# A change to a kernel

A Trainium2 kernel in Tile for eight cores. Each change is traced through the code before it is run; then its result is given, and at the end why.

## The inputs

From the reference program:

~~~python
D_MODEL = 2048
BATCH = 1
SEQ = 512
DEPTH = 1
N_HEADS_A = 8
HEAD_DIM_A = 128
D_A = N_HEADS_A * HEAD_DIM_A
MOBA_BLOCK = 256
MOBA_TOPK = 3
Q_CHUNK = 32
N_BUCKETS = 32
MAX_DISTANCE = 128
N_HEADS_B = 8
QK_DIM_B = 128
V_DIM_B = 128
D_B_QK = N_HEADS_B * QK_DIM_B
D_B = N_HEADS_B * V_DIM_B
RET_CHUNK = 128
ROT_BASE = 10000.0
D_PLE = 256
EPS = 1e-6
SPLIT_SIZES = (D_A, D_A, D_A, D_A, D_B_QK, D_B_QK, D_B, D_B, D_MODEL, D_MODEL)
D_IN = sum(SPLIT_SIZES)
kernel_name = 'hybrid_moba_retention_gated_block'
_drawn_inputs = setup_float32
def setup_float32(seed: int = 0) -> dict:
    key = jax.random.key(0)
    ks = jax.random.split(key, 13)
    f32 = jnp.float32
    nrm = lambda k, shape, s: jax.random.normal(k, shape, f32) * s
    return {
        'x': nrm(ks[0], (BATCH, SEQ, D_MODEL), 1.0),
        'p': nrm(ks[1], (DEPTH, BATCH, SEQ, D_PLE), 1.0),
        'g_mix': 1.0 + nrm(ks[2], (DEPTH, D_MODEL), 0.02),
        'w_in': nrm(ks[3], (DEPTH, D_MODEL, D_IN), D_MODEL ** -0.5),
        'w_a': nrm(ks[4], (DEPTH, D_A, D_MODEL), D_A ** -0.5),
        'w_b': nrm(ks[5], (DEPTH, D_B, D_MODEL), D_B ** -0.5),
        'w_out': nrm(ks[6], (DEPTH, D_MODEL, D_MODEL), D_MODEL ** -0.5),
        'g_ple': 1.0 + nrm(ks[7], (DEPTH, D_MODEL), 0.02),
        'w_ple_gate': nrm(ks[8], (DEPTH, D_MODEL, D_MODEL), D_MODEL ** -0.5),
        'w_ple_proj': nrm(ks[9], (DEPTH, D_PLE, D_MODEL), D_PLE ** -0.5),
        'rel_bias': nrm(ks[10], (N_BUCKETS, N_HEADS_A), 0.5),
        'g_final': 1.0 + nrm(ks[11], (D_MODEL,), 0.02),
    }
def setup_float32(seed=0):
    import zlib
    import numpy as np
    out = dict(_drawn_inputs(seed))
    spreads = {}
    factors = {'g_mix': 4.705, 'g_ple': 8.0, 'rel_bias': 3.112, 'g_final': 2.905}
    for name, (base, spread) in spreads.items():
        noise = np.random.default_rng([zlib.crc32(name.encode()), seed]).standard_normal(out[name].shape)
        drawn = base * np.exp(spread * noise) if base else spread * noise
        out[name] = __import__('jax').numpy.asarray(drawn.astype(out[name].dtype))
    for name, factor in factors.items():
        out[name] = (out[name] * factor).astype(out[name].dtype)
    return out
def setup_inputs():
    return {k: jnp.asarray(v).astype(jnp.bfloat16) for k, v in setup_float32(0).items()}
~~~

## The kernel

This version passes the check below. Parts that the changes do not touch are left out, as marked.

~~~python
import math
import ml_dtypes
import numpy as np
from concourse import bass, mybir
BF = mybir.dt.bfloat16
F32 = mybir.dt.float32
AF = mybir.ActivationFunctionType
ALU = mybir.AluOpType
AX = mybir.AxisListType
EIGHT = ("core_a", "core_b", "hbm")
S = 512
D = 2048
H = 8
EPS = 1e-6
MASKED = -3.0e38
def input_shard_spec():
    return {
        "x": (None, None, EIGHT),
        "g_mix": (None, EIGHT),
# ... lines 20 to 24 left out
        "rel_bias": (None, EIGHT),
        "g_ple": (None, EIGHT),
        "g_final": (EIGHT,),
    }
def _t5_bucket(n):
    nf = np.maximum(n, 1).astype(np.float32)
    large = 16 + (np.log(nf / np.float32(16)) / np.float32(math.log(8.0)) * np.float32(16)).astype(np.int32)
    return np.where(n < 16, n, np.minimum(large, 31))
def _tables():
    bf = ml_dtypes.bfloat16
    ident = np.eye(128, dtype=np.float32)
    perm = np.zeros((128, 128), np.float32)
    for i in range(64):
        perm[2 * i + 1, 2 * i] = -1.0
        perm[2 * i, 2 * i + 1] = 1.0
    theta = (1.0 / (10000.0 ** np.linspace(0.0, 1.0, 64, dtype=np.float32))).astype(np.float32)
    ang = (np.arange(S, dtype=np.float32)[:, None] * theta[None, :]).astype(np.float64)
    cos = np.repeat(np.cos(ang).T, 2, axis=0)
    sin = np.repeat(np.sin(ang).T, 2, axis=0)
    lg = np.log(1.0 - 2.0 ** (-5.0 - np.arange(H)))
    diff = np.arange(S)[None, :] - np.arange(128)[:, None]
    dec = np.where(diff >= 0, np.exp(np.maximum(diff, 0)[None] * lg[:, None, None]), 0.0) * 128 ** -0.5
    dist = 511 - np.arange(640)
    hot = np.zeros((32, 640), np.float32)
    for u in range(512):
        hot[_t5_bucket(np.array(dist[u]))[()], u] = 1.0
    neg = np.where(dist >= 0, 0.0, MASKED).astype(np.float32)[None, :]
    return dict(
        ident=ident.astype(bf),
        flip=ident[::-1].copy().astype(bf),
        perm=perm.astype(bf),
        cos=cos.astype(bf),
        sin=sin.astype(bf),
        dec=dec.astype(bf),
        hot=hot.astype(bf),
        neg=neg.astype(bf),
    )
def kernel(tc, ins, outs):
    nc = tc.nc
    tab = {k: nc.inline_tensor(v, name="tab_" + k) for k, v in _tables().items()}
    with (
        tc.tile_pool(name="sb", bufs=1) as sb,
        tc.tile_pool(name="wk", bufs=2) as wk,
        tc.tile_pool(name="ps", bufs=1, space=bass.MemoryType.PSUM) as ps,
# ... lines 69 to 81 stand in the diff
        _Body(tc, ins, outs[0], tab, sb, wk, ps, sh).run()
class _Body:
    def __init__(self, tc, ins, out, tab, sb, wk, ps, sh):
        self.tc, self.ins, self.out, self.tab = tc, ins, out, tab
        self.sb, self.wk, self.ps, self.sh = sb, wk, ps, sh
    def run(self):
        tc, nc, ins, out, tab = self.tc, self.tc.nc, self.ins, self.out, self.tab
        sb, wk, ps, sh = self.sb, self.wk, self.ps, self.sh
        V, A, G, T = nc.vector, nc.scalar, nc.gpsimd, nc.tensor
        w_in = ins["w_in"]
        HALF = [slice(0, 256), slice(256, 512)]
        def mm_tile(name):
            return ps.tile([128, 512], F32, name=name, tag="mm", bufs=5)
        def tp_tile(name):
            return ps.tile([128, 1024], BF, name=name, tag="tp", bufs=2)
        def o_tile(name):
            return ps.tile([128, 512], F32, name=name, tag="o", bufs=1)
        def f512(name, n=512):
            return wk.tile([128, n], F32, name=name, tag="f512", bufs=4)
# ... lines 101 to 115 stand in the diff
            src = w_in[0, :, bass.ds(pid * 256 + 8192, 256)].rearrange("(r j p) c -> j p r c", j=2, p=128)
            eng.dma_start(out=w_ga[j][:], in_=src[j])
        def load_w(name, col, width):
            t = sb.tile([128, 16, width], BF, name=name, tag=name)
            nc.sync.dma_start(
                out=t[:], in_=w_in[0, :, bass.ds(pid * width + col, width)].rearrange("(k p) c -> p k c", p=128)
            )
            return t
        def load_c(name, tag, src):
            t = sb.tile([128, 8, 256], BF, name=name, tag=tag)
            nc.sync.dma_start(out=t[:], in_=src.rearrange("(k p) c -> p k c", p=128))
            return t
        load_ga(0, nc.sync)
        hot = sb.tile([32, 640], BF, name="hot")
        nc.sync.dma_start(out=hot[:], in_=tab["hot"][:, :])
        relb = sb.tile([32, 1], BF, name="relb")
        nc.sync.dma_start(out=relb[:], in_=ins["rel_bias"][:, :])
        neg = sb.tile([1, 640], BF, name="neg")
        nc.sync.dma_start(out=neg[:], in_=tab["neg"][:, :])
        flip = sb.tile([128, 128], BF, name="flip")
        nc.sync.dma_start(out=flip[:], in_=tab["flip"][:, :])
        perm = sb.tile([128, 128], BF, name="perm")
        nc.sync.dma_start(out=perm[:], in_=tab["perm"][:, :])
        gplr = sb.tile([2, 128], BF, name="gplr")
        nc.sync.dma_start(out=gplr[:], in_=ins["g_ple"][0, :].rearrange("(k p) -> k p", p=128))
        load_ga(1, nc.sync)
        warm = sb.tile([128, 256], BF, name="warm")
        G.memset(warm[:], 0.0)
        ones_b = sb.tile([128, 128], BF, name="ones_b")
        G.memset(ones_b[:], 1.0)
        wact = sb.tile([128, 4], F32, name="wact")
# ... lines 147 to 161 stand in the diff
            def parted(pattern):
                sem = free.pop(0)
                sent = []
                def send(dst, src):
                    sent.append((dst, cc.remote_dma_broadcast_einops(dst, src, remote_sem=sem, repeat=pattern)))
                def wait():
                    cc.wait_inc(sem, sum(n for _, n in sent), acquire=[d for d, _ in sent])
                return send, wait
            def gather(dst, src, pattern="R p c -> S p R c"):
                send, wait = parted(pattern)
                send(dst, src)
                wait()
            p_warm = o_tile("p_warm")
            def warm_up(n):
                for _ in range(n):
# ... lines 177 to 188 stand in the diff
                pts.append(pt)
                for j in range(2):
                    for t in range(2):
                        T.transpose(
                            pt[:, j * 256 + t * 128 : j * 256 + t * 128 + 128],
# ... lines 194 to 212 stand in the diff
            p_b2 = mm_tile("p_b2")
            T.matmul(p_b2[0:1, 0:128], relb[:], hot[:, 512:640], start=True, stop=True)
            bvec = sb.tile([1, 640], BF, name="bvec")
            V.tensor_tensor(bvec[:, 0:512], p_b[0:1, :], neg[:, 0:512], ALU.add)
            V.tensor_tensor(bvec[:, 512:640], p_b2[0:1, 0:128], neg[:, 512:640], ALU.add)
            bflip = sb.tile([128, 512], BF, name="bflip")
# ... lines 219 to 227 stand in the diff
            sin = sb.tile([128, S], BF, name="sin")
            nc.sync.dma_start(out=sin[:], in_=tab["sin"][:, :])
            w_kb = load_w("w_kb", 5120, 128)
            w_zb = load_w("w_zb", 7168, 128)
            w_v = sb.tile([128, 16, 2, 128], BF, name="w_v", tag="w_v")
            for j, col in enumerate((2048, 6144)):
                nc.sync.dma_start(
                    out=w_v[:, :, j, :],
                    in_=w_in[0, :, bass.ds(pid * 128 + col, 128)].rearrange("(k p) c -> p k c", p=128),
                )
            dec = sb.tile([128, S], BF, name="dec")
            nc.sync.dma_start(out=dec[:], in_=tab["dec"][bass.ds(pid, 1), :, :].rearrange("o p c -> (o p) c"))
            p_sb = sb.tile([128, 4, 256], BF, name="p_sb")
            nc.sync.dma_start(out=p_sb[:], in_=ins["p"][0, 0, :, :].rearrange("(t p) c -> p t c", p=128))
            wp = sb.tile([128, 2, 256], BF, name="wp")
            nc.sync.dma_start(out=wp[:], in_=ins["w_ple_proj"][0, :, :].rearrange("(k p) c -> p k c", p=128))
            gfin = sb.tile([128, 256], BF, name="gfin")
            nc.sync.dma_start(out=gfin[:], in_=ins["g_final"][None, :].to_broadcast([128, 256]))
            w_za = load_w("w_za", 3072, 128)
            w_gb = load_w("w_gb", 10240, 256)
            p_ga = [[mm_tile("p_ga00"), mm_tile("p_ga01")], [mm_tile("p_ga10"), mm_tile("p_ga11")]]
            def ga_mm(i, h):
                for r in range(8):
                    for j in range(2):
# ... lines 252 to 258 stand in the diff
            ga_mm(0, 0)
# ... lines 260 to 273 stand in the diff
            p_R = o_tile("p_R")
            for i in range(2):
                T.matmul(
                    p_R[:], ones_b[:], diag[:, i].rearrange("p t c -> p (t c)"), start=(i == 0), stop=(i == 1)
                )
            R = sb.tile([128, S], F32, name="R")
            V.tensor_copy(R[:], p_R[:])
            Rq = sb.tile([128, S], F32, name="Rq")
            A.mul(Rq[:], R[:], 128 ** -0.5)
            t_g = [sb.tile([128, 2, S], BF, name=f"t_g{i}") for i in range(2)]
            def sig(dst, p, r):
                g = f512("gtmp", r.shape[-1])
                V.tensor_tensor(g[:], p, r, ALU.mult)
                A.activation(dst, g[:], AF.Tanh, scale=0.5)
            ga_mm(1, 1)
            for h in range(2):
                for j in range(2):
                    sig(t_g[0][:, j, HALF[h]], p_ga[h][j][:, 0:256], R[:, HALF[h]])
            def proj(w, name, lo=0):
                p = mm_tile(name)
                for k in range(16):
                    T.matmul(p[:], w[:, k, lo : lo + 128], xT(k), start=(k == 0), stop=(k == 15))
                return p
            def split(p, scale, name):
                f = f512(name + "_f")
                V.tensor_tensor(f[:], p[:], scale[:], ALU.mult)
                hi = sb.tile([128, S], BF, name=name + "_hi")
                A.copy(hi[:], f[:])
                lo = sb.tile([128, S], BF, name=name + "_lo")
                V.tensor_tensor(lo[:], f[:], hi[:], ALU.subtract)
                return hi, lo
            qa_hi, qa_lo = split(proj(w_qa, "p_qa"), Rq, "qa")
            ka_hi, ka_lo = split(proj(w_ka, "p_ka"), R, "ka")
            p_qb = proj(w_qb, "p_qb")
            qb = sb.tile([128, S], BF, name="qb", tag="qb")
            V.tensor_tensor(qb[:], p_qb[:], R[:], ALU.mult)
            p_bias = o_tile("p_bias")
            T.matmul(p_bias[:], flip[:], bflip[:], start=True, stop=True)
            bias = sb.tile([128, 512], F32, name="bias", tag="x_sb")
            A.copy(bias[:], p_bias[:])
            pe, sm = [None] * 4, [None] * 4
            def soft_in(t):
                n = 128 * (t + 1)
                p = mm_tile(f"p_s{t}")
                qs = slice(t * 128, t * 128 + 128)
                T.matmul(p[:, 0:n], qa_hi[:, qs], ka_hi[:, 0:n], start=True, stop=False)
                T.matmul(p[:, 0:n], qa_hi[:, qs], ka_lo[:, 0:n], start=False, stop=False)
                T.matmul(p[:, 0:n], qa_lo[:, qs], ka_hi[:, 0:n], start=False, stop=True)
                s = f512("s_sb")
                V.tensor_tensor(s[:, 0:n], p[:, 0:n], bias[:, 384 - 128 * t : 512], ALU.add)
                nmx = sb.tile([128, 1], F32, name=f"nmx{t}")
                V.tensor_reduce(nmx[:], s[:, 0:n], AX.X, ALU.max, negate=True)
                pe[t] = b512(f"pe{t}", [128, 512])
                sm[t] = sb.tile([128, 1], F32, name=f"sm{t}")
                A.activation(pe[t][:, 0:n], s[:, 0:n], AF.Exp, bias=nmx[:], accum_out=sm[t][:])
            pn = [sb.tile([128, 512], BF, name=f"pn{t}", tag=f"pn{t}") for t in range(4)]
            pT_a = [sb.tile([128, 4, 128], BF, name=f"pT_a{t}") for t in range(4)]
            def soft_out(t):
                n = 128 * (t + 1)
                rs = sb.tile([128, 1], F32, name=f"rs{t}")
                V.reciprocal(rs[:], sm[t][:])
                V.tensor_scalar(pn[t][:, 0:n], pe[t][:, 0:n], rs[:], None, ALU.mult)
            def trans_a(t):
                pt = tp_tile(f"ptp{t}")
                for j in range(t + 1):
                    T.transpose(pt[:, j * 128 : j * 128 + 128], pn[t][:, j * 128 : j * 128 + 128], ident[:])
                A.copy(pT_a[t][:, 0 : t + 1, :].rearrange("p j c -> p (j c)"), pt[:, 0 : 128 * (t + 1)])
            def rotate(q, name):
                t1 = b512("rt1", [128, S])
                V.tensor_tensor(t1[:], q[:], cos[:], ALU.mult)
                pp = o_tile("pp_" + name)
                T.matmul(pp[:], perm[:], q[:], start=True, stop=True)
                t2 = b512("rt2", [128, S])
                V.tensor_tensor(t2[:], pp[:], sin[:], ALU.mult)
                r = sb.tile([128, S], BF, name=name)
                V.tensor_tensor(r[:], t1[:], t2[:], ALU.add)
                return r
            soft_in(0)
            soft_in(1)
            p_kb = proj(w_kb, "p_kb")
            soft_out(0)
            soft_out(1)
            qbT = rotate(qb, "qbT")
            soft_in(2)
            soft_in(3)
            trans_a(0)
            trans_a(1)
            kb = sb.tile([128, S], BF, name="kb", tag="kb")
            V.tensor_tensor(kb[:], p_kb[:], R[:], ALU.mult)
            wa = load_c("wa", "w_ga0", ins["w_a"][0, :, :])
            wb = load_c("wb", "w_ga1", ins["w_b"][0, :, :])
            w_o = [
                load_c(f"w_o{i}", t, ins["w_out"][0, 1024 * i : 1024 * i + 1024, :])
                for i, t in enumerate(("w_qa", "w_ka"))
            ]
            p_zb = proj(w_zb, "p_zb")
            soft_out(2)
            soft_out(3)
# ... lines 372 to 386 stand in the diff
            def proj_v(t):
                p = mm_tile(f"p_v{t}")
# ... lines 389 to 395 stand in the diff
                    )
                A.activation(v_sb[t][:].rearrange("p j c -> p (j c)"), p[:, 0:256], AF.Copy, scale=r1[:, t : t + 1])
            pT_b = [sb.tile([128, 512], BF, name=f"pT_b{j}", tag=f"pT_b{j}") for j in range(4)]
            def scores_b(j):
                n = 512 - 128 * j
                p = mm_tile(f"p_sb{j}")
# ... lines 402 to 415 stand in the diff
                    T.transpose(
                        ptp[:, k * 512 + t * 128 : k * 512 + t * 128 + 128],
                        p_sb[:, t, k * 128 : k * 128 + 128],
                        ident[:],
                    )
            A.copy(pT[:].rearrange("p k c -> p (k c)"), ptp[:])
            gpl = sb.tile([128, 2], F32, name="gpl")
            ptg = tp_tile("ptg")
            T.transpose(ptg[:, 0:2], gplr[:], ident[0:2, 0:2])
            V.tensor_scalar(gpl[:], ptg[:, 0:2], 0.5 * D ** 0.5, None, ALU.mult)
            proj_v(3)
            w_g = sb.tile([128, 16, 256], BF, name="w_g", tag="w_v")
            nc.sync.dma_start(out=w_g[:], in_=ins["w_ple_gate"][0, :, :].rearrange("(k p) c -> p k c", p=128))
            pw = sb.tile([128, 4, 256], F32, name="pw", tag="w_qb")
            def pw_tile(t):
                p = mm_tile(f"p_pw{t}")
                for k in range(2):
                    T.matmul(
# ... lines 434 to 442 stand in the diff
                    T.matmul(
                        p_ob[:, t * 128 : t * 128 + 128],
                        pT_b[j][:, t * 128 : t * 128 + 128],
                        v_sb[j][:, 1, :],
                        start=(j == 0),
                        stop=(j == t),
                    )
            sso = sb.tile([128, 4], F32, name="sso")
            for t in range(4):
                junk = wk.tile([128, 128], BF, name="junko", tag="junko")
                A.activation(junk[:], p_ob[:, t * 128 : t * 128 + 128], AF.Square, accum_out=sso[:, t : t + 1])
            ro = sb.tile([128, 4], F32, name="ro")
            sso2 = sb.tile([128, 4], F32, name="sso2")
            V.tensor_scalar(sso2[:], sso[:], 128 * EPS, None, ALU.add)
            G.tensor_tensor(ro[:], sso2[:], mhalf[:], ALU.pow)
            on = sb.tile([128, 4, 128], BF, name="on")
            for t in range(4):
                V.tensor_scalar(on[:, t, :], p_ob[:, t * 128 : t * 128 + 128], ro[:, t : t + 1], None, ALU.mult)
            p_ya = o_tile("p_ya")
            for t in range(4):
                for j in range(t + 1):
                    T.matmul(
                        p_ya[:, t * 128 : t * 128 + 128],
                        v_sb[j][:, 0, :],
                        pT_a[t][:, j, :],
# ... lines 468 to 608 stand in the diff
                V.scalar_tensor_tensor(fs[:, 0:n], x3[:], D ** 0.5, gfin[:, lo:hi], ALU.mult, ALU.mult)
                send(dst.bitcast(U16), fs[:].bitcast(U16))
            p_gt = [None] * 4
            def gate_in(t):
                p_gt[t] = mm_tile(f"p_gt{t}")
                gate_mm(t, p_gt[t], 0, 256)
            def gate_end(t):
                gate_out(t, p_gt[t], 0, 256, sh["f"][t][:, 0:8, :], gather)
            r3 = [sb.tile([128, 1], F32, name=f"r3{t}") for t in range(4)]
            def rms3(t):
                f = sh["f"][t]
                sr = sb.tile([128, 1], F32, name=f"fsr{t}")
                if t < 3:
                    V.tensor_reduce(sr[:], f[:, :, 256:258].bitcast(F32).rearrange("p r c -> p (r c)"), AX.X, ALU.add)
                else:
                    V.tensor_reduce(
                        sr[:], f[:, :, :, 128:130].bitcast(F32).rearrange("p j r c -> p j (r c)"), AX.XY, ALU.add
                    )
# ... lines 627 to 684 stand in the diff
            final(3)
~~~

## The check

Each version is built for the chip and then run in the instruction-level simulator with its race detector on. The run must end, and the outputs must be finite and agree with the reference within bounds. A version can fail by a data race, a semaphore race, a deadlock, NaN or inf, wrong values, a read of memory that it has not written, or a refusal by the build. The simulator fills memory that was never written with NaN and refuses most reads of bytes that still belong to an earlier tile. Tile gives a tile its slot at its first write; tiles of one tag take their slots in the order in which the code first writes them, while other ready work may be reordered; a deadlock over slots is found when the kernel is built. The race detector takes semaphore waits and drains, with what follows from them, as order. Queue order serves between TensorE's matmuls and transposes, except in the row-tile case below; on another engine it does not order a compute instruction's write after an earlier compute instruction's read, whatever the distance. It also counts as data races, when nothing orders them, two engines on one PSUM bank and 32-partition quadrant, reads included; two matmuls from different row tiles of one tiling mode into one bank and quadrant; and two Pool instructions in which different Q7 cores both read or both write the same 16 partitions, the cores being counted from each operand's start partition. A wait on an engine's compute instruction covers its earlier compute instructions. Most reads of SBUF or PSUM bytes last written under another tensor's name are refused, padding included.

## Change 1, to the kernel above

~~~diff
--- before.py
+++ after.py
@@ -69,13 +69,12 @@
         tc.manual_schedule(),
     ):
         sh = dict(
-            xT=[sb.tile([128, 8, S], BF, name=f"xT{j}") for j in range(2)],
-            ssq=[sb.tile([128, 9, 4], F32, name="ssq_all")],
+            xT=[sb.tile([128, 8, S], BF, name="xT0"), sb.tile([128, 8, 8 + S], BF, name="xT1")],
             ya=[sb.tile([128, 8, S], BF, name="ya_all")],
             yb=[sb.tile([128, 8, S], BF, name="yb_all")],
-            m=[sb.tile([128, 8, 256], BF, name=f"m_all{i}") for i in range(4)],
-            x2=[sb.tile([128, 8, 256], BF, name=f"x_all{i}") for i in range(4)],
-            s2=[sb.tile([128, 9, 2], F32, name=f"s_all{h}") for h in range(2)],
+            m=[sb.tile([128, 2, 8, 128], BF, name=f"m_all{t}") for t in range(4)],
+            x2=[sb.tile([128, 2, 8, 128], BF, name=f"x_all{t}") for t in range(4)],
+            s2=[sb.tile([128, 9], F32, name=f"s_all{t}") for t in range(4)],
             f=[sb.tile([128, 9, 258], BF, name=f"f_all{t}") for t in range(3)]
             + [sb.tile([128, 2, 9, 130], BF, name="f_all3")],
         )
@@ -101,15 +100,16 @@
         def b512(name, shape, dt=BF):
             return wk.tile(shape, dt, name=name, tag="b512", bufs=6)
         x_sb = sb.tile([128, 4, 256], BF, name="x_sb", tag="x_sb")
+        gmr = sb.tile([2, 128], BF, name="gmr")
         for h in range(2):
             A.dma_start(
                 out=x_sb[:, 2 * h : 2 * h + 2, :],
                 in_=ins["x"][0, HALF[h], :].rearrange("(t p) c -> p t c", p=128),
             )
+            if h == 0:
+                A.dma_start(out=gmr[:], in_=ins["g_mix"][0, :].rearrange("(k p) -> k p", p=128))
         ident = sb.tile([128, 128], BF, name="ident")
         nc.sync.dma_start(out=ident[:], in_=tab["ident"][:, :])
-        gmr = sb.tile([2, 128], BF, name="gmr")
-        A.dma_start(out=gmr[:], in_=ins["g_mix"][0, :].rearrange("(k p) -> k p", p=128))
         pid = nc.sync.partition_id()
         w_ga = [sb.tile([128, 8, 256], BF, name=f"w_ga{j}", tag=f"w_ga{j}") for j in range(2)]
         def load_ga(j, eng):
@@ -147,15 +147,14 @@
         A.activation(wact[:], warm[:, 0:4], AF.Tanh)
         mhalf = sb.tile([128, 4], F32, name="mhalf")
         V.memset(mhalf[:], -0.5)
-        V.memset(sh["ssq"][0][:, 8, :], D * EPS)
-        for h in range(2):
-            V.memset(sh["s2"][h][:, 8, :], D * EPS)
+        for t in range(4):
+            V.memset(sh["s2"][t][:, 8:9], D * EPS)
         for t in range(3):
             V.memset(sh["f"][t][:, 8, 256:258].bitcast(F32), D * EPS)
         V.memset(sh["f"][3][:, 0, 8, 128:130].bitcast(F32), D * EPS)
         V.memset(sh["f"][3][:, 1, 8, 128:130].bitcast(F32), 0.0)
         cc_ctx = tc.collective(
-            replica_groups=[list(range(8))], shared_outs=[t[:] for ts in sh.values() for t in ts], sems=19
+            replica_groups=[list(range(8))], shared_outs=[t[:] for ts in sh.values() for t in ts], sems=22
         )
         with cc_ctx as cc:
             free = list(cc.sems)
@@ -177,12 +176,10 @@
                     T.matmul(p_warm[:, 0:256], warm[:, 0:128], warm[:], start=True, stop=True)
             warm_up(9)
             gm = sb.tile([128, 2], F32, name="gm")
-            pg = tp_tile("pgm")
-            T.transpose(pg[:, 0:2], gmr[:], ident[0:2, 0:2])
-            V.tensor_scalar(gm[:], pg[:, 0:2], D ** 0.5, None, ALU.mult)
-            xs_own = sb.tile([128, 2, S], BF, name="xs_own", tag="xs_own")
+            U16 = mybir.dt.uint16
+            xs0 = sb.tile([128, S], BF, name="xs0")
+            xs1 = sb.tile([128, 8 + S], BF, name="xs1")
             xoT = sb.tile([128, 2, S], BF, name="xoT")
-            ssq = sb.tile([128, 4], F32, name="ssq")
             pts = []
             for h in range(2):
                 pt = tp_tile(f"pt{h}")
@@ -194,19 +191,26 @@
                             x_sb[:, 2 * h + t, j * 128 : j * 128 + 128],
                             ident[:],
                         )
-                V.tensor_scalar(xs_own[:, 0, HALF[h]], pt[:, 0:256], gm[:, 0:1], None, ALU.mult)
-                gather(sh["xT"][0][:, :, HALF[h]], xs_own[:, 0, HALF[h]])
-                for t in range(2):
+                if h == 0:
+                    pg = ps.tile([128, 1024], BF, name="pgm", tag="mm", bufs=5)
+                    T.transpose(pg[:, 0:2], gmr[:], ident[0:2, 0:2])
+                    V.tensor_scalar(gm[:], pg[:, 0:2], D ** 0.5, None, ALU.mult)
+                V.tensor_scalar(xs0[:, HALF[h]], pt[:, 0:256], gm[:, 0:1], None, ALU.mult)
+                gather(sh["xT"][0][:, :, HALF[h]], xs0[:, HALF[h]])
+                for t in range(2 * h, 2 * h + 2):
                     junk = b512("junk", [128, 256])
-                    A.activation(junk[:], x_sb[:, 2 * h + t, :], AF.Square, accum_out=ssq[:, 2 * h + t : 2 * h + t + 1])
-            gather(sh["ssq"][0][:, 0:8, :], ssq[:])
+                    A.activation(
+                        junk[:], x_sb[:, t, :], AF.Square, accum_out=xs1[:, 2 * t : 2 * t + 2].bitcast(F32)
+                    )
+            A.copy(xoT[:, :, HALF[0]], pts[0][:, 0:512].rearrange("p (j c) -> p j c", j=2))
             for h in range(2):
-                A.activation(xs_own[:, 1, HALF[h]], pts[h][:, 256:512], AF.Copy, scale=gm[:, 1:2])
-                gather(sh["xT"][1][:, :, HALF[h]], xs_own[:, 1, HALF[h]])
-            for h in range(2):
-                A.copy(xoT[:, :, HALF[h]], pts[h][:, 0:512].rearrange("p (j c) -> p j c", j=2))
-            def xT(k):
-                return sh["xT"][k % 2][:, k // 2, :]
+                lo, hi = (0, 264) if h == 0 else (264, 520)
+                A.activation(xs1[:, 8 + h * 256 : 264 + h * 256], pts[h][:, 256:512], AF.Copy, scale=gm[:, 1:2])
+                gather(sh["xT"][1][:, :, lo:hi].bitcast(U16), xs1[:, lo:hi].bitcast(U16))
+            A.copy(xoT[:, :, HALF[1]], pts[1][:, 0:512].rearrange("p (j c) -> p j c", j=2))
+            def xT(k, lo=0, hi=S):
+                o = 8 * (k % 2)
+                return sh["xT"][k % 2][:, k // 2, o + lo : o + hi]
             warm_up(8)
             p_b = mm_tile("p_b")
             T.matmul(p_b[0:1, :], relb[:], hot[:, 0:512], start=True, stop=True)
@@ -219,9 +223,9 @@
             src = bvec[0:1, 0:512]
             src = bass.AP(tensor=src.tensor, offset=src.offset, ap=[list(src.ap[0]), [1, 128], [1, 512]])
             warm_up(4)
+            nc.sync.dma_start(out=bflip[:], in_=src)
             w_qa = load_w("w_qa", 0, 128)
             w_ka = load_w("w_ka", 1024, 128)
-            nc.sync.dma_start(out=bflip[:], in_=src)
             w_qb = load_w("w_qb", 4096, 128)
             cos = sb.tile([128, S], BF, name="cos")
             nc.sync.dma_start(out=cos[:], in_=tab["cos"][:, :])
@@ -252,7 +256,7 @@
                         T.matmul(
                             p_ga[h][j][:, 0:256],
                             w_ga[i][:, r, j * 128 : j * 128 + 128],
-                            sh["xT"][i][:, r, HALF[h]],
+                            xT(2 * r + i, h * 256, h * 256 + 256),
                             start=(i == 0 and r == 0),
                             stop=(i == 1 and r == 7),
                         )
@@ -260,14 +264,16 @@
             ga_mm(0, 1)
             ga_mm(1, 0)
             ms = sb.tile([128, 4], F32, name="ms")
-            V.tensor_reduce(ms[:], sh["ssq"][0][:].rearrange("p r t -> p t r"), AX.X, ALU.add)
+            V.tensor_reduce(ms[:], sh["xT"][1][:, :, 0:8].bitcast(F32).rearrange("p r t -> p t r"), AX.X, ALU.add)
+            ms2 = sb.tile([128, 4], F32, name="ms2")
+            V.tensor_scalar(ms2[:], ms[:], D * EPS, None, ALU.add)
             r1 = sb.tile([128, 4], F32, name="r1")
-            G.tensor_tensor(r1[:], ms[:], mhalf[:], ALU.pow)
+            G.tensor_tensor(r1[:], ms2[:], mhalf[:], ALU.pow)
             r1h = sb.tile([128, 4], BF, name="r1h")
             V.tensor_copy(r1h[:], r1[:])
             r1l = sb.tile([128, 4], F32, name="r1l")
             V.tensor_tensor(r1l[:], r1[:], r1h[:], ALU.subtract)
-            diag = sb.tile([128, 2, 4, 128], BF, name="diag")
+            diag = sb.tile([128, 2, 4, 128], BF, name="diag", tag="diag")
             for t in range(4):
                 V.tensor_scalar(diag[:, 0, t, :], ident[:], r1[:, t : t + 1], None, ALU.mult)
                 V.tensor_scalar(diag[:, 1, t, :], ident[:], r1l[:, t : t + 1], None, ALU.mult)
@@ -372,15 +378,13 @@
             kbT = rotate(kb, "kbT")
             trans_a(2)
             trans_a(3)
-            zs = [sb.tile([128, S], BF, name=f"zs{i}") for i in range(2)]
+            zs_b = sb.tile([128, S], BF, name="zs_b")
             def silu_in(p, sl):
                 z = f512("ztmp", sl.stop - sl.start)
                 V.tensor_tensor(z[:], p[:, sl], R[:, sl], ALU.mult)
                 th = f512("zth", sl.stop - sl.start)
                 A.activation(th[:], z[:], AF.Tanh, scale=0.5)
                 return z, th
-            def silu_out(i, sl, z, th):
-                V.scalar_tensor_tensor(zs[i][:, sl], th[:], 1.0, z[:], ALU.add, ALU.mult)
             ALL = slice(0, 512)
             zb = silu_in(p_zb, ALL)
             v_sb = [sb.tile([128, 2, 128], BF, name=f"v_sb{t}") for t in range(4)]
@@ -389,7 +393,7 @@
                 for k in range(16):
                     T.matmul(
                         p[:, 0:256],
-                        xT(k)[:, t * 128 : t * 128 + 128],
+                        xT(k, t * 128, t * 128 + 128),
                         w_v[:, k, :, :].rearrange("p j c -> p (j c)"),
                         start=(k == 0),
                         stop=(k == 15),
@@ -402,14 +406,14 @@
                 T.matmul(p[:, 0:n], kbT[:, j * 128 : j * 128 + 128], qbT[:, j * 128 : 512], start=True, stop=True)
                 V.tensor_tensor(pT_b[j][:, 128 * j : 512], p[:, 0:n], dec[:, 0:n], ALU.mult)
             proj_v(0)
-            silu_out(1, ALL, *zb)
+            V.scalar_tensor_tensor(zs_b[:], zb[1][:], 1.0, zb[0][:], ALU.add, ALU.mult)
             proj_v(1)
             scores_b(0)
             scores_b(1)
             proj_v(2)
             scores_b(2)
             scores_b(3)
-            pT = sb.tile([128, 2, S], BF, name="pT", tag="xs_own")
+            pT = sb.tile([128, 2, S], BF, name="pT", tag="diag")
             ptp = tp_tile("ptp_p")
             for k in range(2):
                 for t in range(4):
@@ -434,9 +438,6 @@
                         p[:, 0:256], pT[:, k, t * 128 : t * 128 + 128], wp[:, k, :], start=(k == 0), stop=(k == 1)
                     )
                 A.mul(pw[:, t, :], p[:, 0:256], 0.5)
-            p_za = mm_tile("p_za")
-            for k in range(4):
-                T.matmul(p_za[:], w_za[:, k, :], xT(k), start=(k == 0), stop=False)
             p_ob = mm_tile("p_ob")
             for t in range(4):
                 for j in range(t + 1):
@@ -468,141 +469,119 @@
                         start=(j == 0),
                         stop=(j == t),
                     )
-            for k in range(4, 14):
-                T.matmul(p_za[:], w_za[:, k, :], xT(k), start=False, stop=False)
-            pob = tp_tile("pob")
-            for t in range(4):
-                T.transpose(pob[:, t * 128 : t * 128 + 128], on[:, t, :], ident[:])
-            for k in range(14, 16):
-                T.matmul(p_za[:], w_za[:, k, :], xT(k), start=False, stop=(k == 15))
+            p_za = mm_tile("p_za")
+            for k in range(16):
+                T.matmul(p_za[:], w_za[:, k, :], xT(k), start=(k == 0), stop=(k == 15))
+                if k == 11:
+                    pob = tp_tile("pob")
+                    for t in range(4):
+                        T.transpose(pob[:, t * 128 : t * 128 + 128], on[:, t, :], ident[:])
             y = [sb.tile([128, S], BF, name=f"y{i}", tag=("qb", "kb")[i]) for i in range(2)]
             ysend = [parted("R p c -> S p R c") for _ in range(2)]
-            def y_out(i, p, c, h):
-                V.scalar_tensor_tensor(y[i][:, HALF[h]], p[:, HALF[h]], c, zs[i][:, HALF[h]], ALU.mult, ALU.mult)
-                ysend[h][0](sh[("ya", "yb")[i]][0][:, :, HALF[h]], y[i][:, HALF[h]])
-            y_out(1, pob, 0.5 * 128 ** 0.5, 0)
-            y_out(1, pob, 0.5 * 128 ** 0.5, 1)
-            za = [silu_in(p_za, HALF[h]) for h in range(2)]
             for h in range(2):
-                silu_out(0, HALF[h], *za[h])
-                y_out(0, p_ya, 0.5, h)
+                V.scalar_tensor_tensor(
+                    y[1][:, HALF[h]], pob[:, HALF[h]], 0.5 * 128 ** 0.5, zs_b[:, HALF[h]], ALU.mult, ALU.mult
+                )
+                ysend[h][0](sh["yb"][0][:, :, HALF[h]], y[1][:, HALF[h]])
+            for h in range(2):
+                z, th = silu_in(p_za, HALF[h])
+                zy = f512("zy", 256)
+                V.scalar_tensor_tensor(zy[:], z[:], 0.5, p_ya[:, HALF[h]], ALU.mult, ALU.mult)
+                V.scalar_tensor_tensor(y[0][:, HALF[h]], th[:], 1.0, zy[:], ALU.add, ALU.mult)
+                ysend[h][0](sh["ya"][0][:, :, HALF[h]], y[0][:, HALF[h]])
                 ysend[h][1]()
-            def gb(h):
+            def rows(t):
+                return slice(t * 128, t * 128 + 128)
+            def gb(t, between=None):
+                p = [mm_tile(f"p_gb{t}{j}") for j in range(2)]
                 for j in range(2):
-                    p = mm_tile(f"p_gb{h}{j}")
                     for k in range(16):
                         T.matmul(
-                            p[:, 0:256],
+                            p[j][:, 0:128],
                             w_gb[:, k, j * 128 : j * 128 + 128],
-                            xT(k)[:, HALF[h]],
+                            xT(k, t * 128, t * 128 + 128),
                             start=(k == 0),
                             stop=(k == 15),
                         )
-                    sig(t_g[1][:, j, HALF[h]], p[:, 0:256], R[:, HALF[h]])
-            def branch(p, w, yy, h, j):
-                for k in range(8):
-                    T.matmul(
-                        p[:, j * 256 : j * 256 + 256],
-                        w[:, k, j * 128 : j * 128 + 128],
-                        yy[:, k, HALF[h]],
-                        start=(k == 0),
-                        stop=(k == 7),
-                    )
-            def merge(h, between=()):
+                    sig(t_g[1][:, j, rows(t)], p[j][:, 0:128], R[:, rows(t)])
+            def merge(t):
                 send, wait = parted("R p c -> S p R c")
-                p_a = mm_tile(f"p_a{h}")
-                p_b = mm_tile(f"p_bm{h}")
+                pp = [mm_tile(f"p_a{t}"), mm_tile(f"p_bm{t}")]
                 for j in range(2):
-                    cs = slice(j * 256, j * 256 + 256)
-                    branch(p_b, wb, sh["yb"][0], h, j)
-                    tb = f512("tb", 256)
-                    V.scalar_tensor_tensor(tb[:], t_g[1][:, j, HALF[h]], 1.0, p_b[:, cs], ALU.add, ALU.mult)
-                    branch(p_a, wa, sh["ya"][0], h, j)
-                    ta = f512("ta", 256)
-                    V.scalar_tensor_tensor(ta[:], t_g[0][:, j, HALF[h]], 1.0, p_a[:, cs], ALU.add, ALU.mult)
-                    m = sb.tile([128, 256], BF, name=f"m{h}{j}")
-                    V.tensor_tensor(m[:], ta[:], tb[:], ALU.add)
-                    send(sh["m"][2 * h + j][:], m[:])
-                    if j == 0:
-                        for f in between:
-                            f(0)
+                    tt = [None, None]
+                    for i, w, yy in ((1, wb, sh["yb"][0]), (0, wa, sh["ya"][0])):
+                        p = pp[i][:, j * 128 : j * 128 + 128]
+                        for k in range(8):
+                            T.matmul(
+                                p, w[:, k, j * 128 : j * 128 + 128], yy[:, k, rows(t)], start=(k == 0), stop=(k == 7)
+                            )
+                        tt[i] = f512("tt", 128)
+                        V.scalar_tensor_tensor(tt[i][:], t_g[i][:, j, rows(t)], 1.0, p, ALU.add, ALU.mult)
+                    m = sb.tile([128, 128], BF, name=f"m{t}{j}")
+                    V.tensor_tensor(m[:], tt[0][:], tt[1][:], ALU.add)
+                    send(sh["m"][t][:, j], m[:])
                 wait()
-            x2T = [sb.tile([128, 2, 256], BF, name=f"x2T{h}", tag=f"pn{h}") for h in range(2)]
-            sq = [sb.tile([128, 2, 256], BF, name=f"sq{h}", tag=f"pT_b{h}") for h in range(2)]
-            def outproj(h, j, send, parts=1):
-                p = mm_tile(f"p_x2{h}{j}")[:, 0:256]
-                for i in range(2):
-                    for r in range(8):
-                        k = 2 * r + i
-                        T.matmul(
-                            p,
-                            w_o[k // 8][:, k % 8, j * 128 : j * 128 + 128],
-                            sh["m"][2 * h + i][:, r, :],
-                            start=(i == 0 and r == 0),
-                            stop=(i == 1 and r == 7),
-                        )
-                xf = f512("xf", 256)
-                xs = sb.tile([128, 256], BF, name=f"xs{h}{j}")
-                n = 256 // parts
-                for u in range(parts):
-                    c = slice(u * n, u * n + n)
-                    cx = slice(h * 256 + u * n, h * 256 + u * n + n)
-                    V.scalar_tensor_tensor(xf[:, c], p[:, c], 0.5, xoT[:, j, cx], ALU.mult, ALU.add)
-                    V.tensor_scalar(xs[:, c], xf[:, c], gpl[:, j : j + 1], None, ALU.mult)
-                    send(sh["x2"][2 * h + j][:, :, c], xs[:, c])
-                A.activation(sq[h][:, j, :], xf[:], AF.Square)
-                V.tensor_copy(x2T[h][:, j, :], xf[:])
-            def sums2(h):
-                p = mm_tile(f"p_ss{h}")
-                for u in range(2):
-                    for j in range(2):
-                        T.matmul(
-                            p[:, u : u + 1],
-                            sq[h][:, j, u * 128 : u * 128 + 128],
-                            ones_b[:, 0:1],
-                            start=(j == 0),
-                            stop=(j == 1),
-                        )
-                s2 = sb.tile([128, 2], F32, name=f"s2{h}")
-                V.tensor_copy(s2[:], p[:, 0:2])
-                gather(sh["s2"][h][:, 0:8, :], s2[:])
-            r2 = [sb.tile([128, 2], F32, name=f"r2{h}") for h in range(2)]
-            def rms2(h):
-                sr = sb.tile([128, 2], F32, name=f"sr{h}")
-                V.tensor_reduce(sr[:], sh["s2"][h][:].rearrange("p r c -> p c r"), AX.X, ALU.add)
-                G.tensor_tensor(r2[h][:], sr[:], mhalf[:, 0:2], ALU.pow)
-            xr = [sb.tile([128, 2, 256], BF, name=f"xr{h}", tag=f"pn{h + 2}") for h in range(2)]
-            def rows2(h):
-                pt = tp_tile(f"ptx2{h}")
-                for u in range(2):
-                    for j in range(2):
-                        T.transpose(
-                            pt[:, u * 256 + j * 128 : u * 256 + j * 128 + 128],
-                            x2T[h][:, j, u * 128 : u * 128 + 128],
-                            ident[:],
-                        )
-                A.copy(xr[h][:].rearrange("p u c -> p (u c)"), pt[:, 0:512])
+            xq = [sb.tile([128, 4, 128], BF, name=f"xq{t}", tag=f"pn{t}") for t in range(4)]
+            x2T = [t[:, 0:2] for t in xq]
+            sq = [t[:, 2:4] for t in xq]
+            def outproj(t):
+                send, wait = parted("R p c -> S p R c")
+                pp = [mm_tile(f"p_x2{t}{j}") for j in range(2)]
+                for j in range(2):
+                    p = pp[j][:, 0:128]
+                    for i in range(2):
+                        for r in range(8):
+                            k = 2 * r + i
+                            T.matmul(
+                                p,
+                                w_o[k // 8][:, k % 8, j * 128 : j * 128 + 128],
+                                sh["m"][t][:, i, r, :],
+                                start=(i == 0 and r == 0),
+                                stop=(i == 1 and r == 7),
+                            )
+                    xf = f512("xf", 128)
+                    xs = sb.tile([128, 128], BF, name=f"xs{t}{j}")
+                    V.scalar_tensor_tensor(xf[:], p, 0.5, xoT[:, j, rows(t)], ALU.mult, ALU.add)
+                    V.tensor_scalar(xs[:], xf[:], gpl[:, j : j + 1], None, ALU.mult)
+                    send(sh["x2"][t][:, j], xs[:])
+                    A.activation(sq[t][:, j, :], xf[:], AF.Square)
+                    V.tensor_copy(x2T[t][:, j, :], xf[:])
+                wait()
+            xr = [sb.tile([128, 512], BF, name=f"xr{t}", tag=f"pT_b{t}")[:, 0:256] for t in range(4)]
+            def sums2(t):
+                p = mm_tile(f"p_ss{t}")
+                for j in range(2):
+                    T.matmul(p[:, 0:1], sq[t][:, j, :], ones_b[:, 0:1], start=(j == 0), stop=(j == 1))
+                s2 = sb.tile([128, 1], F32, name=f"s2{t}")
+                V.tensor_copy(s2[:], p[:, 0:1])
+                gather(sh["s2"][t][:, 0:8].rearrange("p (r c) -> p r c", c=1), s2[:])
+                pt = tp_tile(f"ptx2{t}")
+                for j in range(2):
+                    T.transpose(pt[:, j * 128 : j * 128 + 128], x2T[t][:, j, :], ident[:])
+                A.copy(xr[t], pt[:, 0:256])
+            r2 = [sb.tile([128, 1], F32, name=f"r2{t}") for t in range(4)]
+            def rms2(t):
+                sr = sb.tile([128, 1], F32, name=f"sr{t}")
+                V.tensor_reduce(sr[:], sh["s2"][t][:], AX.X, ALU.add)
+                G.tensor_tensor(r2[t][:], sr[:], mhalf[:, 0:1], ALU.pow)
             def gate_mm(t, p, lo, hi):
-                h, u = t // 2, t % 2
                 for i in range(2):
                     for r in range(8):
                         T.matmul(
                             p[:, lo:hi],
-                            sh["x2"][2 * h + i][:, r, u * 128 : u * 128 + 128],
+                            sh["x2"][t][:, i, r, :],
                             w_g[:, 2 * r + i, lo:hi],
                             start=(i == 0 and r == 0),
                             stop=(i == 1 and r == 7),
                         )
-            U16 = mybir.dt.uint16
             def gate_out(t, p, lo, hi, dst, send):
-                h, u = t // 2, t % 2
                 n = hi - lo
                 th = b512("th", [128, n], F32)
-                A.activation(th[:], p[:, lo:hi], AF.Tanh, scale=r2[h][:, u : u + 1])
+                A.activation(th[:], p[:, lo:hi], AF.Tanh, scale=r2[t][:])
                 uu = b512("uu", [128, n], F32)
                 V.scalar_tensor_tensor(uu[:], th[:], 1.0, pw[:, t, lo:hi], ALU.add, ALU.mult)
                 x3 = b512("x3", [128, n], F32)
-                V.tensor_tensor(x3[:], uu[:], xr[h][:, u, lo:hi], ALU.add)
+                V.tensor_tensor(x3[:], uu[:], xr[t][:, lo:hi], ALU.add)
                 fs = sb.tile([128, n + 2], BF, name=f"fs{t}_{lo}")
                 junk = b512("junk3", [128, n])
                 A.activation(junk[:], x3[:], AF.Square, accum_out=fs[:, n : n + 2].bitcast(F32))
@@ -627,58 +606,58 @@
                 G.tensor_tensor(r3[t][:], sr[:], mhalf[:, 0:1], ALU.pow)
             def final(t):
                 f = sh["f"][t]
-                o = sb.tile([128, 8, 256], BF, name=f"o_sb{t}", tag=("w_za", "w_zb")[t % 2])
-                rows = slice(t * 128, t * 128 + 128)
+                o = sb.tile([128, 8, 256], BF, name=f"o_sb{t}", tag=("w_za", "w_zb", "w_kb")[t % 3])
                 if t < 3:
                     src, dst = f[:, 0:8, 0:256], o[:]
                 else:
                     src = f[:, :, 0:8, 0:128].rearrange("p j r c -> p r j c")
                     dst = o[:].rearrange("p r (j c) -> p r j c", j=2)
                 V.tensor_scalar(dst[:, 0:3], src[:, 0:3], r3[t][:], None, ALU.mult)
-                A.activation(dst[:, 6:8], src[:, 6:8], AF.Copy, scale=r3[t][:])
-                V.tensor_scalar(dst[:, 3:6], src[:, 3:6], r3[t][:], None, ALU.mult)
-                if t < 3:
-                    nc.sync.dma_start(out=out[0, rows, :], in_=o[:].rearrange("p r c -> p (r c)"))
-                else:
-                    nc.sync.dma_start(out=out[0, rows, 0:768], in_=o[:, 0:3].rearrange("p r c -> p (r c)"))
-                    A.dma_start(out=out[0, rows, 1536:2048], in_=o[:, 6:8].rearrange("p r c -> p (r c)"))
-                    nc.sync.dma_start(out=out[0, rows, 768:1536], in_=o[:, 3:6].rearrange("p r c -> p (r c)"))
+                A.activation(dst[:, 5:8], src[:, 5:8], AF.Copy, scale=r3[t][:])
+                V.tensor_scalar(dst[:, 3:5], src[:, 3:5], r3[t][:], None, ALU.mult)
+                nc.sync.dma_start(out=out[0, rows(t), 0:768], in_=o[:, 0:3].rearrange("p r c -> p (r c)"))
+                A.dma_start(out=out[0, rows(t), 1280:2048], in_=o[:, 5:8].rearrange("p r c -> p (r c)"))
+                nc.sync.dma_start(out=out[0, rows(t), 768:1280], in_=o[:, 3:5].rearrange("p r c -> p (r c)"))
             gb(0)
+            gb(1)
             merge(0)
             pw_tile(0)
+            gb(2)
+            merge(1)
             pw_tile(1)
-            gb(1)
-            send0, wait0 = parted("R p c -> S p R c")
-            outproj(0, 0, send0)
-            outproj(0, 1, send0)
-            wait0()
-            merge(1, (sums2, rows2))
+            outproj(0)
+            gb(3)
+            sums2(0)
+            merge(2)
             rms2(0)
+            outproj(1)
             gate_in(0)
+            sums2(1)
             gate_end(0)
+            merge(3)
+            rms2(1)
             pw_tile(2)
+            outproj(2)
+            gate_in(1)
+            sums2(2)
+            gate_end(1)
+            rms3(0)
+            outproj(3)
+            rms2(2)
+            gate_in(2)
+            sums2(3)
             pw_tile(3)
-            send1, wait1 = parted("R p c -> S p R c")
-            outproj(1, 0, send1)
-            rms3(0)
-            outproj(1, 1, send1, 2)
-            wait1()
             final(0)
-            gate_in(1)
-            sums2(1)
-            rms2(1)
-            gate_end(1)
-            rows2(1)
-            gate_in(2)
             gate_end(2)
+            rms2(3)
             rms3(1)
-            final(1)
             send3, wait3 = parted("R p c -> S p R c")
             for j in range(2):
                 p3 = mm_tile(f"p_gt3{j}")
                 gate_mm(3, p3, 128 * j, 128 * j + 128)
                 gate_out(3, p3, 128 * j, 128 * j + 128, sh["f"][3][:, j, 0:8, :], send3)
             wait3()
+            final(1)
             rms3(2)
             final(2)
             rms3(3)
~~~

### Trace

**1. The hunks.**
- Shared tiles: `ssq` is gone. `xT1` is widened to [128,8,520]. `m` and `x2` become four [128,2,8,128], and `s2` four [128,9].
- Loads: `gmr` is loaded between the two `x` halves on the Activation queue.
- Setup: `s2` memsets go to column 8; `sems` goes from 19 to 22.
- Front: `pgm` moves from tag "tp" to "mm". `xs_own` splits into `xs0` and `xs1`. The sums of squares travel as fp32 bits in `xs1[:, 0:8]`. `xT(k, lo, hi)` adds an offset of 8 for odd k.
- `bflip`'s DMA goes ahead of `w_qa`.
- `ga_mm` reads through `xT`. `ms2` adds the epsilon. `diag` gets a tag, which `pT` takes over.
- `zs` shrinks to `zs_b`; `p_za` is computed whole, later; `y[0]` goes through `zy`.
- Tail: `gb`, `merge`, `outproj`, `sums2` and `rms2` run per 128 rows. `xq` takes tags `pn{t}`, `xr` takes `pT_b{t}`, `o_sb` rotates over three tags, and the calls are reordered.

**2. The packed `xs1`.** Is every byte of the first send written? That send covers columns 0 to 263. Columns 0:8 come from `accum_out=xs1[:, 2 * t : 2 * t + 2].bitcast(F32)` for t = 0..3, at bytes 0, 4, 8 and 12, each 4-byte aligned. `range(2 * h, 2 * h + 2)` gives t = 0,1 and then 2,3, all before the loop that sends. Columns 8:264 come from the activation with h = 0; h = 1 writes 264:520 and sends 264:520. The spans meet without overlap. Source and destination are both viewed as `U16`, so no cast touches the fp32 bits.

**3. Reading it back.** `sh["xT"][1][:, :, 0:8].bitcast(F32)` is [128,8,4] with a row of 1040 bytes, a multiple of 4. Rearranged to `p t r`, it reduces over eight cores to [128,4]. The old epsilon row added `D * EPS` once; `ms2` adds it once. `xT(0)` is tile 0, row 0, 0:512; `xT(7)` is tile 1, row 3, 8:520; `xT(15)` is tile 1, row 7, 8:520, the last column. In `ga_mm`, `xT(2 * r + i, ...)` is tile i, row r, as before. The header columns never enter a matmul.

**4. `pgm` in "mm".** A [128,1024] bf16 tile is 2048 bytes, one bank, like the others. Banks: 5 + 2 + 1 = 8. The transpose runs after `pt0`'s; it needs `gmr` and `ident`, both from earlier DMAs. `gm` is written before its first reader, the `xs0` scaling. Then `p_b`, `p_b2` and four `p_ga` follow: the sixth and seventh mm tiles need slots of `pgm` and `p_b`, whose last readers are Vector ops written earlier. "tp" now gets `pt0`, `pt1`, then `ptp0`; the last reader of each `pts` entry is an `xoT` copy, before `trans_a(0)`.

**5. PSUM sharing of `pts`.** Vector reads `pts[h]` for `xs0`, and Activation reads it for `xs1` and `xoT`. The Trainium skill's PSUM page makes two engines on one bank and quadrant a collision even for reads. No hand-written semaphore orders these; Tile's bank tracker orders same-bank accesses of two engines within a tensor. That closes it. `p_a`/`p_bm` with j = 1 beside Vector's read of j = 0 close alike.

**6. `bflip` ahead of `w_qa`.** Can the sync queue wait on something behind itself? `bflip` needs `bvec`, which needs `p_b`, `p_b2` and `neg`; these need `relb`, `hot` and `neg`, all issued earlier. TensorE reaches `p_b` after transposes that need `x_sb`, `gmr` and `ident`. None needs `w_qa`. No cycle.

**7. Semaphores.** Each `parted` pops one. New count: `xT0` 2, `xT1` 2, `ysend` 2, `merge` 4, `outproj` 4, `sums2` 4, `gate_end` 3, `send3` 1 = 22. `sems=22`. The old count is 2+1+2+2+2+2+2+3+1 = 17 against 19, so two were spare if `cc.sems` holds all that are asked for. If the builder kept two for itself, 22 would be two short; no printed line shows such a reserve, and `list(cc.sems)` is read as the whole set. Each semaphore serves one wait whose total sums all its sends. `ysend[0]` has `yb` and `ya` of half 0 in its list when it waits.

**8. `y` and the late `p_za`.** `zs_b` is (tanh+1)·z as before. `zy` = 0.5·z·`p_ya` has one PSUM input, and `y[0]` = (th+1)·zy equals the old product. `f512` has four slots: h = 0 takes three; h = 1 takes the fourth, then those of `z0` and `th0`, whose last readers come earlier in Vector order. The transposes at k == 11 go to `pob`, another bank, so `p_za`'s accumulation bits stay.

**9. Tail indices.** For t = 0, 1 and 3, `rows(t)` is 0:128, 128:256 and 384:512.
- `send(sh["m"][t][:, j], m[:])`: the destination is [128,8,128] for a [128,128] source; `outproj` reads `[:, i, r, :]` with k = 2r+i.
- `x2` follows the same scheme in `gate_mm`.
- `s2`: columns 0:8 seen as [128,8,1] for a [128,1] source; column 8 comes from the memset. The reduce of [128,9] gives [128,1], and `scale=r2[t][:]` is [P,1].

**10. Slots reused.** `xq[t]` is 512 bf16 in `pn{t}`, last read by `trans_a(t)`. Both halves are written before `sums2` reads them. `xr[t]` writes 0:256 and reads only within it; `pT_b{t}`'s last readers are `p_ob`'s matmuls. `pT` follows `diag`, last read by `p_R`. `o_sb2` takes `w_kb`, read by `p_kb` long before; `o_sb3` waits on `o_sb0`'s DMAs, already issued. Source tiles of sends (`m`, `xs`, `s2`, `fs`) have names of their own: `xs0`/`xs1` and `xs00`…`xs31` do not collide. SBUF shrinks: about 3 KiB of `xs_own` and `zs0` goes, as does `pT`'s dependence on `xs_own`; about 2.2 KiB comes.

**11. Call order.** Does any reader precede its writer?
- `merge(2)` needs `gb(2)`; `merge(3)` needs `gb(3)`: both earlier.
- `gate_in(1)` needs `outproj(1)`. `gate_end(1)` needs `rms2(1)`, `sums2(1)` and `pw_tile(1)`: all earlier.
- `gate_end(2)` needs `rms2(2)`, `pw_tile(2)` and `xr[2]` from `sums2(2)`: earlier.
- The last gate needs `rms2(3)` and `pw_tile(3)`: earlier.
- `final(1)` needs `rms3(1)`; `rms3(2)` follows `gate_end(2)`.

Mm tiles alive together in the tail, such as `p_gt2` with `p_ss3` or `p_pw3`, stay below five. Across cores each send precedes its own wait in one common order, so no two cores wait on each other.

**12. Output.** `o` splits at 3 and 5 blocks: columns 0:768, 768:1280 and 1280:2048, covering the row once. `dst[:, 5:8]` on Activation and `dst[:, 3:5]` on Vector are disjoint. `rows` is now the function, and the old local is removed, so `rows(t)` resolves. `U16` is defined before both uses.

**13. Weighing.** No step ends in a fault. The riskiest new access is the reduce over `sh["xT"][1][:, :, 0:8]`, whose bytes ride with the first half; it is closed by `gather(sh["xT"][1][:, :, lo:hi].bitcast(U16), ...)` with lo = 0, whose wait acquires those bytes. What remains is the unseen meaning of `sems`. The forecast is a pass.

Verdict before the run: it passes the check (chance of passing: 86 in 100).

### Result

The version passed the check.

## Why change 1 passed

A near version deadlocked:

~~~text
concourse.bass_interp.DeadlockException: Deadlock detected!
Tile pgm_189 (needed by I-190, InstMatmult from kernel.py::196) is waiting for a slot of tag 'o' of pool 'ps' (bufs=1); all of that tag's slots are held by p_warm_170.
If the tiles on a line above must be live at the same time, raise bufs= for their tag or give some of them another tag.
Core 0, ins I-191, InstTensorScalarPtr from kernel.py::197 deadlocked waiting for instruction I-190, InstMatmult from kernel.py::196 to complete in instruction I-191
Core 0, ins I-192, InstTensorScalarPtr from kernel.py::198 deadlocked waiting for instruction I-191, InstTensorScalarPtr from kernel.py::197 to complete in instruction I-192
[cut]
~~~

From that version to this one:

~~~diff
--- before.py
+++ after.py
@@ -193,5 +193,5 @@
                         )
                 if h == 0:
-                    pg = ps.tile([128, 1024], BF, name="pgm", tag="o", bufs=1)
+                    pg = ps.tile([128, 1024], BF, name="pgm", tag="mm", bufs=5)
                     T.transpose(pg[:, 0:2], gmr[:], ident[0:2, 0:2])
                     V.tensor_scalar(gm[:], pg[:, 0:2], D ** 0.5, None, ALU.mult)
~~~

The likeliest place to break was the slot given to `pgm`. The transpose into it stands between the two x halves, while `p_warm = o_tile("p_warm")` still has work to come: `warm_up(9)` stands before it and `warm_up(8)` after it. Tag "o" has `bufs=1`, and a tile's release depends on all its accessors.

The near version put `pgm` under `tag="o", bufs=1`. Its message says that `pgm` "is waiting for a slot of tag 'o' of pool 'ps' (bufs=1); all of that tag's slots are held by p_warm_170". The code supplies the rest of the cycle: the matmuls of `warm_up(8)` must finish before `p_warm` is released, and they come after the `pgm` transpose on TensorE. The Vector instruction that forms `gm` (I-191) then waits on I-190, and the one that uses it (I-192) waits on I-191, as their lines show.

Here the line reads `tag="mm", bufs=5`. `pgm` is the first tile of that tag, so a slot is free. Its only reader is the `V.tensor_scalar(gm[:], pg[:, 0:2], ...)` on the next line but one. Six more mm tiles follow up to `p_ga11`; the sixth and seventh of the tag can take the slots of `pgm` and `p_b`, whose readers are written earlier. The four `p_ga` tiles fit in five slots. Each tile is one 2048-byte bank, and 5 + 2 + 1 = 8 banks.

On a chip. No chip run of this version is shown, and a pass in the simulator leaves that open.

The trace in hindsight. Step 4 decided it: it traced `pgm` through the five mm slots and found each earlier holder's last reader already written. It did not say why "o" would fail; step 13 called the reduce over the packed header the riskiest access, while the near run points at the tag.

One detail of step 4 is false: "the last reader of each `pts` entry is an `xoT` copy". For `pts[0]` the copy into `xoT[:, :, HALF[0]]` comes first, and the activation into `xs1` with h = 0 reads `pts[0]` after it. For `pts[1]` the words are true. Both readers still precede `trans_a(0)`, so the conclusion stands.

Step 7 left a doubt about a reserve of semaphores; its count of 22 is right, and the pass settles that they suffice.

To carry over, when a PSUM tile moves to another pool tag, check whether a holder of that tag still has instructions written after the new tile's first write: under `tc.manual_schedule()`, with `bufs=1` and those instructions behind it on TensorE, the slot is never released.
